# A change to a kernel

A Trainium2 kernel in Tile for eight cores. Each change is traced through the code before it is run; then its result is given, and at the end why.

## The inputs

From the reference program:

~~~python
D_MODEL = 1024
BATCH = 1
SEQ = 512
DEPTH = 2
GRID_W = 64
CTX_LEN = 256
MIX_W = D_MODEL
N_MIXERS = 4
GROUP_W = MIX_W // N_MIXERS
HEAD_DIM = 64
A_HEADS = GROUP_W // HEAD_DIM
A_KV_HEADS = A_HEADS // 2
A_WINDOW = 128
A_BLOCK = 128
B_CHUNK = 128
B_GROUPS = 4
B_GROUP_W = GROUP_W // B_GROUPS
C_POOLS = (2, 4, 8, 16)
C_GROUP_W = GROUP_W // len(C_POOLS)
D_HEADS = GROUP_W // HEAD_DIM
D_WIN_ROWS = 8
D_WIN_COLS = 16
FF_DIM = ((8 * D_MODEL + 3 * 256 - 1) // (3 * 256)) * 256
ROPE_BASE = 10000.0
NORM_EPS = 1e-6
NEG_INF = -1e30
IN_WIDTHS = (A_HEADS * HEAD_DIM, A_KV_HEADS * HEAD_DIM, A_KV_HEADS * HEAD_DIM,
             GROUP_W, GROUP_W,
             GROUP_W,
             D_HEADS * HEAD_DIM, D_HEADS * HEAD_DIM, D_HEADS * HEAD_DIM)
IN_TOTAL = sum(IN_WIDTHS)
kernel_name = "hymba_style_hybrid_dit_block"
_drawn_inputs = setup_float32
def setup_float32(seed: int = 0) -> dict:
    key = jax.random.key(0)
    ks = jax.random.split(key, 24)
    f32 = jnp.float32
    def nrm(k, shape, s):
        return jax.random.normal(k, shape, f32) * s
    D, L = D_MODEL, DEPTH
    return {
        "x": nrm(ks[0], (BATCH, SEQ, D), 1.0),
        "c": nrm(ks[1], (BATCH, D), 1.0),
        "ctx": nrm(ks[2], (BATCH, CTX_LEN, D), 1.0),
        "c_ctx": nrm(ks[3], (D,), 1.0),
        "w_mod": nrm(ks[4], (L, D, 6 * D), 0.5 * D ** -0.5),
        "b_mod": nrm(ks[5], (L, 6 * D), 0.02),
        "g_mix": 1.0 + nrm(ks[6], (L, D), 0.05),
        "g_ffn": 1.0 + nrm(ks[7], (L, D), 0.05),
        "w_in": nrm(ks[8], (L, D, IN_TOTAL), D ** -0.5),
        "w_out": nrm(ks[9], (L, MIX_W, D), MIX_W ** -0.5),
        "a_q_gain": 1.0 + nrm(ks[10], (L, HEAD_DIM), 0.05),
        "a_k_gain": 1.0 + nrm(ks[11], (L, HEAD_DIM), 0.05),
        "a_sink": nrm(ks[12], (L, A_HEADS), 0.5),
        "b_v_gain": 1.0 + nrm(ks[13], (L, GROUP_W), 0.05),
        "b_w_s": nrm(ks[14], (L, B_GROUPS, B_CHUNK, B_CHUNK), B_CHUNK ** -0.5),
        "b_b_s": 1.0 + nrm(ks[15], (L, B_GROUPS, B_CHUNK), 0.02),
        "c_w_pool": nrm(ks[16], (L, len(C_POOLS), C_GROUP_W, C_GROUP_W), C_GROUP_W ** -0.5),
        "c_scale": 1.0 + nrm(ks[17], (L, GROUP_W), 0.1),
        "d_q_gain": 1.0 + nrm(ks[18], (L, HEAD_DIM), 0.05),
        "d_k_gain": 1.0 + nrm(ks[19], (L, HEAD_DIM), 0.05),
        "d_rpb": nrm(ks[20], (L, D_HEADS, 2 * D_WIN_ROWS - 1, 2 * D_WIN_COLS - 1), 0.1),
        "w_gate": nrm(ks[21], (L, D, FF_DIM), D ** -0.5),
        "w_up": nrm(ks[22], (L, D, FF_DIM), D ** -0.5),
        "w_down": nrm(ks[23], (L, FF_DIM, D), FF_DIM ** -0.5),
    }
def setup_float32(seed=0):
    import zlib
    import numpy as np
    out = dict(_drawn_inputs(seed))
    spreads = {}
    factors = {'ctx': 2.943,
     'g_mix': 3.296,
     'g_ffn': 2.693,
     'a_q_gain': 8.0,
     'a_k_gain': 8.0,
     'a_sink': 8.0,
     'b_v_gain': 7.296,
     'b_b_s': 8.0,
     'c_scale': 3.061,
     'd_q_gain': 8.0,
     'd_k_gain': 8.0,
     'd_rpb': 39.765}
    for name, (base, spread) in spreads.items():
        noise = np.random.default_rng([zlib.crc32(name.encode()), seed]).standard_normal(out[name].shape)
        drawn = base * np.exp(spread * noise) if base else spread * noise
        out[name] = __import__('jax').numpy.asarray(drawn.astype(out[name].dtype))
    for name, factor in factors.items():
        out[name] = (out[name] * factor).astype(out[name].dtype)
    return out
def setup_inputs():
    return {k: jnp.asarray(v).astype(jnp.bfloat16) for k, v in setup_float32(0).items()}
~~~

## The kernel

This version passes the check below. Parts that the changes do not touch are left out, as marked.

~~~python
import numpy as np
import concourse.bass as bass
from concourse import mybir
BF = mybir.dt.bfloat16
F32 = mybir.dt.float32
AF = mybir.ActivationFunctionType
OP = mybir.AluOpType
AXL = mybir.AxisListType
AX = ("core_a", "core_b", "hbm")
GRP = [list(range(8))]
NEG = -1e30
def input_shard_spec():
    return {
        "x": (None, AX, None),
        "ctx": (None, AX, None),
        "c": (None, AX),
        "c_ctx": (AX,),
        "w_mod": (None, AX, None),
        "w_gate": (None, None, AX),
        "w_up": (None, None, AX),
        "w_down": (None, AX, None),
    }
def _bf(a):
    import ml_dtypes
    return np.ascontiguousarray(a.astype(ml_dtypes.bfloat16))
# ... lines 26 to 65 left out
        for (n, per, base, obase) in ((512, 64, 0, 0), (256, 32, 0, 64)):
# ... lines 67 to 85 left out
def kernel(tc, ins, outs):
    nc = tc.nc
    T = {k: nc.inline_tensor(v, name="tab_" + k) for k, v in _tables().items()}
    from contextlib import ExitStack
    with ExitStack() as es:
        W = es.enter_context(tc.sbuf_pool(name="W", bufs=1))
        A = es.enter_context(tc.sbuf_pool(name="A", bufs=1))
        A2 = es.enter_context(tc.sbuf_pool(name="A2", bufs=2))
        PB = es.enter_context(tc.psum_pool(name="PB", bufs=2))
        PP = es.enter_context(tc.psum_pool(name="PP", bufs=2))
        PC = es.enter_context(tc.psum_pool(name="PC", bufs=2))
        dram = es.enter_context(tc.tile_pool(name="dram", bufs=1, space=bass.MemoryType.DRAM))
        def big():
            return PB.tile([128, 1024], F32, name="S")
        def sp(dt=F32):
            return PP.tile([128, 512 if dt == F32 else 1024], dt, name="pt")
        def sc(dt=F32):
            return PC.tile([128, 512 if dt == F32 else 1024], dt, name="bc")
        def exch(pairs, mode, stream=None, after=()):
            with ExitStack() as st:
                for t in after:
                    st.enter_context(tc.issue_after(t.ins))
                with tc.collective(replica_groups=GRP, shared_outs=[o for o, _, _ in pairs], sems=len(pairs), stream=stream) as cc:
                    for i, (o, s, pat) in enumerate(pairs):
                        inc = cc.remote_dma_broadcast_einops(o, s, remote_sem=cc.sems[i], sizes={"j": 4} if "(j p)" in pat else None, **{mode: pat})
                    for i, (o, s, pat) in enumerate(pairs):
                        cc.wait_inc(cc.sems[i], inc, acquire=[o])
                    return cc.last_trigger
        SYNC = mybir.DependencyInfo(mybir.DependencyClass.Sync, mybir.DependencyReason.DATA)
        gate = [None]
        def ld(out, in_, eng=None):
            d = (eng or nc.sync).dma_start(out=out, in_=in_)
            if gate[0] is not None:
                tc.add_manual_dep(d.ins, gate[0].ins.name, SYNC, reason="bulk load behind the exchange")
            return d
# ... lines 121 to 124 left out
        c2 = W.tile([128, 2], BF, name="c2")
        nc.sync.dma_start(out=c2[:, 0:1], in_=ins["c"].rearrange("o d -> d o"))
        nc.scalar.dma_start(out=c2[:, 1:2], in_=ins["c_ctx"][:].rearrange("(d o) -> d o", o=1))
        wm0 = W.tile([128, 6144], BF, name="wm0", tag="wm")
        nc.sync.dma_start(out=wm0[:, 0:2048], in_=ins["w_mod"][0, :, 0:2048])
        cst = W.tile([128, 896], BF, name="cst")
        ident, ones, oblk, flip, rot = [cst[:, i * 128:(i + 1) * 128] for i in range(5)]
        sel = cst[0:4, 640:896].rearrange("p (a b) -> p a b", a=2)
        xsh = W.tile([96, 1024], BF, name="xsh")
# ... lines 134 to 136 left out
        vecr = W.tile([128, 128], BF, name="vecr")
        cs2 = W.tile([128, 2, 512], F32, name="cs2")
        cosT, sinT = cs2[:, 0, :], cs2[:, 1, :]
        pct = W.tile([128, 8], F32, name="pct")
        band = W.tile([128, 4, 96], BF, name="band")
        msk = W.tile([128, 2, 896], BF, name="msk")
        mulT, addT = msk[:, 0, :], msk[:, 1, :]
        vec2r = W.tile([16, 128], BF, name="vec2r")
        wqkv = [W.tile([128, 8, 192], BF, name=f"wqkv{l}") for l in range(2)]
        wbc = {}
        wo = {}
        wg = [W.tile([128, 8, 352], BF, name=f"wg{l}") for l in range(2)]
        wu = [W.tile([128, 8, 352], BF, name=f"wu{l}") for l in range(2)]
        wd = [W.tile([128, 3, 1024], BF, name=f"wd{l}") for l in range(2)]
        wpool = [W.tile([128, 2, 128], BF, name=f"wpool{l}") for l in range(2)]
        wsr = [W.tile([96, 4, 128], BF, name=f"wsr{l}") for l in range(2)]
        bsr = [W.tile([4, 96], BF, name=f"bsr{l}") for l in range(2)]
        rp = W.tile([15, 2, 128], BF, name="rp")
        scr = dram.tile([2 * 16 * 128], BF, name="scr")
        rT = [W.tile([128, 896], BF, name=f"rT{l}") for l in range(2)]
        skr = W.tile([128, 2, 4], BF, name="skr")
# ... lines 158 to 161 left out
        def load_qkv(l):
            wi = ins["w_in"][l].rearrange("(k p) f -> p k f", p=128)
            ld(wqkv[l][:, :, 0:64], wi[:, :, bass.ds(qoff, 64)])
            ld(wqkv[l][:, :, 64:128], wi[:, :, bass.ds(koff, 64)])
            if l:
                load_v(l)
        def load_v(l):
            ld(wqkv[l][:, :, 128:192], ins["w_in"][l].rearrange("(k p) f -> p k f", p=128)[:, :, bass.ds(voff, 64)])
        def load_uv(l):
            wbc[l] = W.tile([128, 8, 768], BF, name=f"wbc{l}", tag="wbc")
            for h in (1, 0):
                ld(wbc[l][:, :, 256 * h:256 * h + 256], ins["w_in"][l].rearrange("(k p) f -> p k f", p=128)[:, :, 512 + 256 * h:768 + 256 * h])
        def load_c(l):
            ld(wbc[l][:, :, 512:768], ins["w_in"][l].rearrange("(k p) f -> p k f", p=128)[:, :, 1024:1280])
        def load_rpb():
            nc.vector.memset(rp[:], 0.0)
            nc.gpsimd.dma_start(out=rp[:, :, 48:79], in_=ins["d_rpb"][:, bass.ds(pidG % 4, 1)].rearrange("l h a b -> (h a) l b"))
        def load_rT(l, eng):
            for r2 in range(2):
                o = l * 2048 + (1 - r2) * 128
                src = scr[o:o + 1]
                src = bass.AP(tensor=src.tensor, offset=src.offset, ap=[[1, 64], [128, 14], [1, 64]])
                ld(rT[l][r2 * 64:(r2 + 1) * 64, :].rearrange("p (m c) -> p m c", c=64), src, eng)
        def load_small(l):
            ws = ins["b_w_s"][l]
            ld(wsr[l][0:64], ws[:, bass.ds((pidS % 2) * 64, 64), :].rearrange("g p q -> p g q"))
            ld(wsr[l][64:96], ws[:, bass.ds((pidS % 4) * 32, 32), :].rearrange("g p q -> p g q"))
            ld(bsr[l][:, 0:64], ins["b_b_s"][l][:, bass.ds((pidS % 2) * 64, 64)])
            ld(bsr[l][:, 64:96], ins["b_b_s"][l][:, bass.ds((pidS % 4) * 32, 32)])
            nc.gpsimd.memset(wpool[l][:], 0.0)
            for g2 in range(2):
                ld(wpool[l][g2 * 64:(g2 + 1) * 64, :, g2 * 64:(g2 + 1) * 64],
                   ins["c_w_pool"][l].rearrange("(a b) c d -> b c a d", b=2)[g2])
        def load_out(l):
            wo[l] = W.tile([128, 8, 1024], BF, name=f"wo{l}", tag="wo")
            w = ins["w_out"][l]
            ld(wo[l][:, 4:8, :], w[256:768, :].rearrange("(k p) n -> p k n", p=128))
            for half, base in ((0, 0), (1, 768)):
                v = w[base:base + 256, :].rearrange("(R j p) n -> j R p n", R=4, j=4)
                for j in range(4):
                    ld(wo[l][half * 64:(half + 1) * 64, j, :], v[j])
        def load_gu(l):
            ld(wg[l][:], ins["w_gate"][l].rearrange("(k p) f -> p k f", p=128))
            ld(wu[l][:], ins["w_up"][l].rearrange("(k p) f -> p k f", p=128))
        def load_dn(l):
            ld(wd[l][:, 0:2, :], ins["w_down"][l][0:256].rearrange("(k p) f -> p k f", p=128))
            ld(wd[l][0:96, 2, :], ins["w_down"][l][256:352])
        nc.vector.memset(vec2r[:], 0.0)
        load_rpb()
        csr = A.tile([128, 2, 72], F32, name="csr", tag="gx")
# ... lines 212 to 216 left out
        ENG = mybir.EngineType
        es.enter_context(tc.manual_schedule(engines={ENG.PE, ENG.Activation, ENG.DVE, ENG.SP}))
        qk = {}
        for tag, Tn in (("x", 512), ("c", 256)):
            qk[tag] = [W.tile([128, Tn], BF, name=f"{a}T{tag}") for a in "qk"]
            for t in qk[tag]:
                nc.vector.memset(t[64:128], 0.0)
        one1 = W.tile([128, 64], BF, name="one1")
        nc.vector.memset(one1[:], 1.0)
        epst = W.tile([128, 1], F32, name="epst")
        nc.vector.memset(epst[:], 1e-6)
        act = nc.scalar.activation
        V = nc.vector
        mm = nc.tensor.matmul
        def lnexp():
            return nc.scalar.preload_act_table_set("natural_log_exp_and_others")
        EPS = 1e-6
        GC = float(np.sqrt(2.0 / np.pi))
        HS = [slice(0, 4), slice(4, 8)]
        last = [None]
        def send(pairs, mode, stream=None):
            last[0] = exch(pairs, mode, stream, after=[last[0]] if last[0] is not None else ())
            return last[0]
        mod = [W.tile([128, 6, 8, 2], F32, name=f"mod{l}") for l in range(2)]
        def modulation(l, wm, s0, s1):
            return mod_send(l, mod_mm(wm, s0, s1), s0, s1)
        def mod_mm(wm, s0, s1):
            n = (s1 - s0) * 8
            ps = sp()
            for i in range(n):
                m = s0 * 8 + i
                mm(ps[:, 2 * i:2 * i + 2], wm[:, m * 128:(m + 1) * 128], cs[:], start=True, stop=True)
            return ps
        def mod_send(l, ps, s0, s1):
            n = (s1 - s0) * 8
            mp = A.tile([128, 2 * n], F32, name=f"mp{l}{s0}", tag="mp")
            V.tensor_copy(mp[:], ps[:, 0:2 * n])
            mg = A.tile([128, 8, 2 * n], F32, name=f"mg{l}{s0}", tag="mg")
            return mg, send([(mg[:], mp[:], "R p f -> S p R f")], "repeat", stream="m")
        def mod_finish(l, mg, s0, s1):
            n = (s1 - s0) * 8
            md = mod[l][:, s0:s1].rearrange("p s k v -> p (s k v)")
            V.tensor_reduce(md, mg[:].rearrange("p r f -> p f r"), AXL.X, OP.add)
            mv = mod[l][:, s0:s1].rearrange("p s k v -> p (s k) v")
            b = vec[:, l * 48 + s0 * 8:l * 48 + s1 * 8].unsqueeze(2).to_broadcast([128, n, 2])
            V.tensor_add(mv, mv, b)
            for s, gb in ((1, 96), (4, 112)):
                if s0 <= s < s1:
                    v = mod[l][:, s]
                    g = vec[:, gb + l * 8:gb + l * 8 + 8].unsqueeze(2).to_broadcast([128, 8, 2])
                    V.scalar_tensor_tensor(v, v, 1.0, g, OP.add, OP.mult)
        def bc(l, s, v, n, h):
            return mod[l][:, s, 4 * h:4 * h + 4, v].unsqueeze(2).to_broadcast([128, 4, n])
        class Norm:
            def __init__(self, l, xt, n, s_sh, s_sc, tag, pads=False, early=False):
                self.l, self.xt, self.n, self.s_sh, self.s_sc, self.tag, self.pads, self.early = l, xt, n, s_sh, s_sc, tag, pads, early
                self.v = 0 if n == 64 else 1
                self.a = A.tile([128, 8, n], F32, name=f"na{self.v}")
                self.sq = A.tile([128, 8, n], BF, name=f"sq{self.v}")
                self.r = A2.tile([128, n], F32, name=f"r{self.v}")
                self.hT = A.tile([128, 8, n], BF, name=f"hT{tag}")
            def half(self, h):
                ks = HS[h]
                act(self.sq[:, ks], self.xt[:, ks], AF.Square)
                if not self.early:
                    e = nc.gpsimd if self.v == 0 else nc.vector
                    e.tensor_tensor(self.a[:, ks], self.xt[:, ks], bc(self.l, self.s_sc, self.v, self.n, h), OP.mult)
            def sums(self):
                ps = sp()
                for k in range(8):
                    mm(ps[:, 0:self.n], ones, self.sq[:, k, :], start=k == 0, stop=k == 7)
                act(self.r[:], ps[:, 0:self.n], AF.Ln, bias=epst[:])
                act(self.r[:], self.r[:], AF.Exp, scale=-0.5)
            def rb(self):
                return self.r[:].unsqueeze(1).to_broadcast([128, 4, self.n])
            def pre(self):
                for h, ks in enumerate(HS):
                    e = nc.gpsimd if self.v == 0 and h else V
                    e.tensor_tensor(self.a[:, ks], self.xt[:, ks], self.rb(), OP.mult)
            def fin(self):
                n, v = self.n, self.v
                H = [A.tile([128, 4, 16 + 8 * n], BF, name=f"H{self.tag}{h}") for h in range(2)]
# ... lines 299 to 309 left out
        vec2 = W.tile([128, 16], F32, name="vec2")
        def prep_gain(l, d):
            gq = W.tile([128, 1], F32, name=f"gq{l}")
            g2 = W.tile([128, 1], F32, name=f"g2{l}")
            V.tensor_mul(gq[:], vec2[:, 10 + l:11 + l], pct[:, 5:6])
            V.tensor_mul(g2[:], vec2[:, 12 + l:13 + l], pct[:, 6:7])
            V.tensor_add(gq[:], gq[:], g2[:])
            V.tensor_scalar_mul(gq[0:64], gq[0:64], 0.125)
            rg = W.tile([128, 128], BF, name=f"rg{l}")
            V.tensor_scalar_mul(rg[:], rot, gq[:])
            d.update(gq=gq, rg=rg)
        def prep_bias(l, d):
            TT = W.tile([128, 896], BF, name=f"TT{l}")
            e = V if l else nc.gpsimd
            e.tensor_tensor(TT[:], rT[l][:], mulT, OP.mult)
            if l:
                V.tensor_tensor(TT[:], TT[:], addT, OP.add)
            d.update(TT=TT)
        def prep_sink(l, d):
            skf = W.tile([128, 1], F32, name=f"skf{l}")
            sk = W.tile([128, 1], BF, name=f"sk{l}")
            t4 = W.tile([128, 4], F32, name=f"t4{l}")
            V.tensor_tensor(t4[:], skr[:, l, :], pct[:, 0:4], OP.mult)
            V.tensor_reduce(skf[:], t4[:], AXL.X, OP.add)
            V.tensor_add(sk[:], skf[:], pct[:, 4:5])
            d.update(sk=sk)
        def prep_bc(l, d):
            wsT = W.tile([128, 4, 96], BF, name=f"wsT{l}")
            tp = PB.tile([128, 2048], BF, name="S")
            for g in range(4):
                nc.tensor.transpose(tp[:, g * 96:(g + 1) * 96], wsr[l][:, g, :], ident[0:96, 0:96])
            nc.scalar.copy(wsT[:].rearrange("p g t -> p (g t)"), tp[:, 0:384])
            bsb = W.tile([128, 2, 96], F32, name=f"bsb{l}")
            ps = big()
            for gp in range(2):
                mm(ps[:, gp * 96:(gp + 1) * 96], sel[:, gp, :], bsr[l][:], start=True, stop=True)
            nc.scalar.copy(bsb[:].rearrange("p g t -> p (g t)"), ps[:, 0:192])
            d.update(wsT=wsT, bsb=bsb)
        class QK:
            def __init__(self, l, H, n, pr, tag):
                self.l, self.H, self.n, self.pr = l, H, n, pr
                self.ss = {}
                Tn = 8 * n
                self.ps = [big(), big()] if n == 64 else [sc()]
                self.sq = A.tile([128, Tn], BF, name=f"qsq{n}")
                self.sd = A.tile([128, Tn], F32, name=f"qsd{n}")
                self.q, self.k = qk[tag]
                if n == 64:
                    self.qn = A.tile([128, Tn], BF, name="qn")
                    self.t1 = A.tile([128, Tn], F32, name="t1")
            def p(self, i):
                return self.ps[i][:, 0:256]
            def proj(self, i, ks=range(8)):
                for k in ks:
                    mm(self.p(i), wqkv[self.l][:, k, 0:128], self.H[k // 4][:, k % 4, 8 + 256 * i:264 + 256 * i], start=k == 0, stop=k == 7)
            def square(self, i):
                c = slice(256 * i, 256 * i + 256)
                act(self.sq[:, c], self.p(i), AF.Square)
                if self.n == 64:
                    nc.scalar.copy(self.qn[:, c], self.p(i))
                    V.scalar_tensor_tensor(self.t1[:, c], self.p(i), self.pr["gq"][:], cosT[:, c], OP.mult, OP.mult)
            def sums(self, i):
                c = slice(256 * i, 256 * i + 256)
                ss = self.ss[i] = sp() if self.n == 64 else self.ps[i]
                mm(ss[:, 256:512], oblk, self.sq[:, c], start=True, stop=True)
                if self.n == 64:
                    mm(ss[:, 0:256], self.pr["rg"][:], self.qn[:, c], start=True, stop=True)
                act(self.sd[:, c], ss[:, 256:512], AF.Ln, bias=epst[:])
                act(self.sd[:, c], self.sd[:, c], AF.Exp, scale=-0.5)
            def rope(self, i):
                c = slice(256 * i, 256 * i + 256)
                t2 = A2.tile([128, 256], F32, name="t2")
                V.tensor_tensor(t2[:], self.ss[i][:, 0:256], sinT[:, c], OP.mult)
                V.tensor_tensor(self.t1[:, c], self.t1[:, c], t2[:], OP.add)
            def fin(self, i):
                c = slice(256 * i, 256 * i + 256)
                if self.n == 64:
                    V.tensor_tensor(self.k[0:64, c], self.t1[64:128, c], self.sd[64:128, c], OP.mult)
                else:
                    gq = self.pr["gq"]
                    V.scalar_tensor_tensor(self.k[0:64, c], self.p(i)[64:128], gq[64:128], self.sd[64:128, c], OP.mult, OP.mult)
            def finx(self, i):
                c = slice(256 * i, 256 * i + 256)
                (nc.gpsimd if self.l else V).tensor_tensor(self.q[0:64, c], self.t1[0:64, c], self.sd[0:64, c], OP.mult)
            def finq(self):
                V.scalar_tensor_tensor(self.q[0:64, :], self.p(0)[0:64], self.pr["gq"][0:64], self.sd[0:64, :], OP.mult, OP.mult)
        def v_proj(l, H, n, tag, late=False, v=None, mid=None):
            nt = 8 * n // 128
            ps = sc() if late else sp()
            for t in range(nt):
                if mid is not None and t == nt // 2:
                    mid()
                for k in range(8):
                    mm(ps[:, t * 64:(t + 1) * 64], H[k // 4][:, k % 4, 8 + 128 * t:136 + 128 * t],
                       wqkv[l][:, k, 128:192], start=k == 0, stop=k == 7)
            if not late:
                v = A.tile([128, nt, 64], BF, name=f"v{tag}")
            return v, lambda: V.tensor_copy(v[:].rearrange("p a b -> p (a b)"), ps[:, 0:nt * 64])
        class Att:
            def __init__(self, pr, q, kts, vts, TT, asrc, n):
                self.pr, self.q, self.kts, self.vts, self.TT, self.asrc, self.n = pr, q, kts, vts, TT, asrc, n
                self.nk = sum(w for _, w in kts)
                self.S_, self.st, self.P, self.pt, self.PT, self.D, self.rb, self.O = {}, {}, {}, {}, {}, {}, {}, {}
            def S(self, i, js=None):
                if i not in self.S_:
                    self.S_[i] = big() if self.n == 64 else sc()
                S = self.S_[i]
# ... lines 417 to 427 left out
            def mx(self, i):
                st = self.st[i] = A.tile([128, 4], F32, name=f"st{i}")
                V.tensor_reduce(st[:, 0:1], self.S_[i][:, 0:self.nk + 1], AXL.X, OP.max, negate=True)
            def ex(self, i):
                st, nk = self.st[i], self.nk
                P = self.P[i] = A2.tile([128, nk + 1], BF, name=f"P{self.n}")
                act(P[:], self.S_[i][:, 0:nk + 1], AF.Exp, bias=st[:, 0:1], accum_out=st[:, 1:2])
            def T(self, i):
                nkt = self.nk // 128
                pt = self.pt[i] = sp(BF) if self.n == 64 else PB.tile([128, 2048], BF, name="S")
                P = self.P[i]
                for kt in range(nkt):
                    nc.tensor.transpose(pt[:, kt * 128:(kt + 1) * 128], P[:, kt * 128:(kt + 1) * 128], ident)
                self.PT[i] = [A2.tile([128, nkt // 2, 128], BF, name=f"PT{self.n}{h}") for h in range(2)]
            def cp(self, i, h):
                if h >= 2:
                    pv = self.pt[i][:, 0:self.nk].rearrange("p (a b) -> p a b", b=128)
                    for g in range(2):
                        (V.tensor_copy if h == 2 else nc.scalar.copy)(self.PT[i][g][:], pv[:, 3 * g:3 * g + 3])
                    return
                nkt = self.nk // 128
                hs = slice(0, nkt // 2) if h == 0 else slice(nkt // 2, nkt)
                pv = self.pt[i][:, 0:self.nk].rearrange("p (a b) -> p a b", b=128)
                (nc.scalar.copy if h else V.tensor_copy)(self.PT[i][h][:], pv[:, hs])
            def dv(self, *js):
                for i in js:
                    V.reciprocal(self.st[i][:, 2:3], self.st[i][:, 1:2])
                for i in js:
                    D = self.D[i] = A2.tile([128, 128], BF, name="D")
                    if self.n == 64 and i >= 2:
                        act(D[:], ident, AF.Copy, scale=self.st[i][:, 2:3])
                    else:
                        V.tensor_scalar_mul(D[:], ident, self.st[i][:, 2:3])
            def pv(self, i, late=False):
                O = self.O[i] = sc() if self.n == 64 else big()
                for kt, (v, vi) in enumerate(self.vts):
                    mm(O[0:64, 0:128], v[:, vi, :], self.PT[i][2 * kt // len(self.vts)][:, kt % (len(self.vts) // 2), :], start=kt == 0, stop=kt == len(self.vts) - 1)
                mm(O[0:64, 128:256], one1[:], self.D[i][:], start=True, stop=True)
                if not late:
                    self.den(i)
            def den(self, i):
                O = self.O[i]
                rb = self.rb[i] = A2.tile([64, 128], F32, name="rb")
                (V.tensor_copy if self.n == 64 and i < 1 else nc.scalar.copy)(rb[:], O[0:64, 128:256])
            def out(self, i):
                nd = 128 // self.n
                V.tensor_tensor(self.asrc[:, i * nd:(i + 1) * nd, :], self.O[i][0:64, 0:128].rearrange("p (s t) -> p s t", s=nd),
                                self.rb[i][:].rearrange("p (s t) -> p s t", s=nd), OP.mult)
            def send(self, tag):
                att = A.tile([128, 4, self.n], BF, name=f"att{tag}", tag=f"att{self.n}")
                tr = send([(att[:], self.asrc[:], "R (j p) S t -> S (R p) j t")], "rearrange", stream="c" if self.n == 32 else None)
                return att, tr
        class Mix:
            def __init__(self, l, pr, hT, H, n):
                self.l, self.pr, self.hT, self.H, self.n = l, pr, hT, H, n
                self.o = 0 if n == 64 else 64
                self.gx = A.tile([128, 256 + 2 * n], F32, name=f"gx{n}", tag="gx")
                self.g = A.tile([128, 256 + 2 * n], F32, name=f"gv{n}", tag=f"gv{n}")
            def uv(self):
                l, n, H = self.l, self.n, self.H
                dv = 2 if n == 64 else 4
                ps = self.ps = sc()
                for k in range(8):
                    mm(ps[:, 0:256], H[k // 4][:, k % 4, bass.ds((pidT // dv) * 128 + 8, 128)], wbc[l][:, k, 256:512], start=k == 0, stop=k == 7)
                if n == 32:
                    self.u()
            def u(self):
                l, n, ps = self.l, self.n, self.ps
                for m in range(2):
                    for k in range(8):
                        mm(ps[:, 256 + m * n:256 + m * n + n], wbc[l][:, k, m * 128:(m + 1) * 128], self.hT[:, k, :], start=k == 0, stop=k == 7)
            def raw(self):
                ps = self.ps[:, 0:256 + 2 * self.n]
                nc.scalar.copy(self.gx[:], ps)
                act(self.g[:], ps, AF.Square)
            def p1(self, e):
                e.tensor_scalar(self.g[:], self.g[:], -2 * 0.044715 * GC, -2 * GC, OP.mult, OP.add)
                e.tensor_tensor(self.g[:], self.g[:], self.gx[:], OP.mult)
            def p1b(self):
                V.tensor_scalar_min(self.g[:], self.g[:], 43.0)
            def sig(self, i):
                if i == 1:
                    act(self.g[:], self.g[:], AF.Ln, bias=1.0)
                else:
                    act(self.g[:], self.g[:], AF.Exp, scale=1.0 if i == 0 else -1.0)
            def p2(self, e):
                for c in (slice(0, 256), slice(256, 256 + 2 * self.n)):
                    e.tensor_tensor(self.g[:, c], self.g[:, c], self.gx[:, c], OP.mult)
            def c(self):
                w = self.n + 16
                cps = sp() if self.n == 64 else big()
                for k in range(8):
                    mm(cps[0:w, 0:256], self.H[k // 4][:, k % 4, bass.ds(pidT * self.n, w)], wbc[self.l][:, k, 512:768], start=k == 0, stop=k == 7)
                self.cin = A.tile([w, 256], BF, name=f"cin{w - 16}")
                nc.scalar.copy(self.cin[:], cps[0:w, 0:256])
            def ln1(self):
                bs = A.tile([128, 6], F32, name=f"bst{self.n}")
                V.bn_stats(bs[:], self.g[:, 0:256])
                mv = A.tile([128, 4], F32, name=f"bmv{self.n}")
                V.bn_aggr(mv[:, 0:2], bs[:])
                self.mv = mv
            def ln2(self):
                mv = self.mv
                act(mv[:, 2:3], mv[:, 1:2], AF.Ln, bias=epst[:])
                act(mv[:, 3:4], mv[:, 2:3], AF.Exp, scale=-0.5)
            def vhat(self):
                mv = self.mv
                vh = self.vh = A.tile([128, 256], BF, name=f"vh{self.n}")
                V.tensor_scalar(vh[:], self.g[:, 0:256], mv[:, 0:1], mv[:, 3:4], OP.subtract, OP.mult)
            def pool(self):
                n, o = self.n, self.o
                pps = big()
                for g in range(4):
                    mm(pps[(g % 2) * 64:(g % 2) * 64 + 64, (g // 2) * n:(g // 2) * n + n],
                       self.cin[:, g * 64:(g + 1) * 64], band[0:n + 16, g, o:o + n], start=True, stop=True)
                pT = self.pT = A.tile([128, 2, n], BF, name=f"pT{n}")
                nc.scalar.copy(pT[:].rearrange("p a b -> p (a b)"), pps[:, 0:2 * n])
            def zp(self):
                l, n = self.l, self.n
                ops_ = (sc() if n == 64 else big())[:, 0:2 * n]
                for gp in range(2):
                    mm(ops_[:, gp * n:gp * n + n], wpool[l][:, gp, :], self.pT[:, gp, :], start=True, stop=True)
                mb = self.mb = A.tile([128, 4, n], BF, name=f"mb{n}")
                for gp in range(2):
                    act(mb[:, 2 + gp, :], ops_[:, gp * n:gp * n + n], AF.Copy, scale=vec2[:, 2 + 2 * l + gp:3 + 2 * l + gp])
            def z(self):
                l, n, o = self.l, self.n, self.o
                zv = (sp() if n == 64 else big())[:, 0:2 * n].rearrange("p (m t) -> p m t", m=2)
                for g in range(4):
                    mm(zv[(g % 2) * 64:(g % 2) * 64 + 64, g // 2, :], self.vh[:, g * 64:(g + 1) * 64],
                       self.pr["wsT"][:, g, o:o + n], start=True, stop=True)
                mb = self.mb
                zt = A.tile([128, 2, n], F32, name=f"zt{n}", tag="gx")
                for gp in range(2):
                    V.scalar_tensor_tensor(zt[:, gp, :], zv[:, gp, :], vec2[:, 6 + 2 * l + gp:7 + 2 * l + gp],
                                           self.pr["bsb"][:, gp, o:o + n], OP.mult, OP.add)
                V.tensor_tensor(mb[:, 0:2, :], zt[:], self.g[:, 256:256 + 2 * n].rearrange("p (m t) -> p m t", m=2), OP.mult)
        class Out:
            def __init__(self, l, mb, xt, n, tag):
                self.l, self.mb, self.xt, self.n = l, mb, xt, n
                self.v = 0 if n == 64 else 1
                self.x1 = A.tile([128, 8, n], F32, name=f"x1{tag}", tag=f"x1{n}")
                self.ps = [big()[:, 0:4 * n].rearrange("p (d t) -> p d t", d=4) for _ in range(2)]
            def mbpart(self, kks):
                for h in range(2):
                    for d in range(4):
                        dt = 4 * h + d
                        for kk in kks:
                            mm(self.ps[h][:, d], wo[self.l][:, kk, dt * 128:(dt + 1) * 128], self.mb[:, kk - 4, :],
                               start=kk == 6 and d == 0, stop=False, skip_group_check=True)
            def attpart(self, att, h):
                for d in range(4):
                    dt = 4 * h + d
                    for kk in range(4):
                        mm(self.ps[h][:, d], wo[self.l][:, kk, dt * 128:(dt + 1) * 128], att[:, kk, :], start=False, stop=kk == 3, skip_group_check=True)
                ks = HS[h]
                V.tensor_tensor(self.x1[:, ks], self.ps[h], bc(self.l, 2, self.v, self.n, h), OP.mult)
                V.tensor_tensor(self.x1[:, ks], self.x1[:, ks], self.xt[:, ks], OP.add)
        class FFN:
            def __init__(self, l, H, n, xt, chunks=None):
                self.l, self.H, self.n, self.xt = l, H, n, xt
                self.v = 0 if n == 64 else 1
                self.Tn = 8 * n
                self.av = A.tile([128, 3, self.Tn], BF, name=f"act{n}")
                self.x2 = A.tile([128, 8, n], F32, name="x2x" if n == 64 else "x2c")
                self.chunks = chunks or [[0, 1, 2, 3], [4, 5, 6, 7]]
                self.dst = []
                self.ps = {}
                self.t = {}
            def up(self, f, w):
                M = 128 if f < 2 else 96
                if self.n == 64:
                    p = self.ps[f, w] = sc() if w else sp()
                elif w:
                    p = self.ps[f, 1] = self.pair[:, 256:512]
                else:
                    self.pair = sc()
                    p = self.ps[f, 0] = self.pair[:, 0:256]
                wt = (wg, wu)[w][self.l]
                for k in range(8):
                    mm(p[0:M, 0:self.Tn], wt[:, k, f * 128:f * 128 + M], self.H[k // 4][:, k % 4, 8:8 + self.Tn], start=k == 0, stop=k == 7)
            def up2(self, f):
                p = [sp(), sc()]
                for h in range(2):
                    for w in range(2):
                        self.ps[f, w] = p[w]
                        for k in range(4 * h, 4 * h + 4):
                            mm(p[w][:, 0:self.Tn], (wg, wu)[w][self.l][:, k, f * 128:(f + 1) * 128], self.H[h][:, k % 4, 8:8 + self.Tn], start=k == 0, stop=k == 7)
            def silu(self, f):
                M = 128 if f < 2 else 96
                t = self.t[f] = A2.tile([128, self.Tn], BF, name=f"sg{self.n}")
                act(t[0:M], self.ps[f, 0][0:M, 0:self.Tn], AF.Silu)
            def gate(self, f):
                M = 128 if f < 2 else 96
                V.tensor_tensor(self.av[0:M, f, :], self.ps[f, 1][0:M, 0:self.Tn], self.t[f][0:M], OP.mult)
            def down(self, c, d):
                ch = self.chunks[c]
                if d == 0:
                    self.src = A.tile([128, 8, len(ch), self.n], BF, name=f"ds{self.n}{c}", tag=f"ds{self.n}{c}" if c < 2 else f"ds32{c - 2}")
                dt = ch[d]
                ps = sp() if d % 2 else sc()
                for f in range(3):
                    M = 128 if f < 2 else 96
                    mm(ps[:, 0:self.Tn], wd[self.l][0:M, f, dt * 128:(dt + 1) * 128], self.av[0:M, f, :], start=f == 0, stop=f == 2)
                (nc.scalar.copy if d % 2 else V.tensor_copy)(self.src[:, :, d, :], ps[:, 0:self.Tn].rearrange("p (s t) -> p s t", s=8))
            def a2a(self, c):
                dst = A.tile([128, 8, len(self.chunks[c]), self.n], BF, name=f"dd{self.n}{c}", tag=f"dd{self.n}{c}" if c < 2 else f"dd32{c - 2}")
                self.dst.append(dst)
                return send([(dst[:], self.src[:], "R p S d t -> S p R d t")], "rearrange",
                            stream="cd"[c] if self.n == 32 else (None, "b", "d", "e")[c])
            def reduce(self, c, dst=None):
                ch = self.chunks[c]
                n, x2, dc = self.n, self.x2, len(ch)
                ps = big()
                for r in range(8):
                    mm(ps[:, 0:dc * n], ident, self.dst[c][:, r].rearrange("p d t -> p (d t)"), start=r == 0, stop=r == 7)
                for o in range(0, dc, 4):
                    ks = slice(ch[o], ch[o] + min(4, dc))
                    m = ks.stop - ks.start
                    g = mod[self.l][:, 5, ks, self.v].unsqueeze(2).to_broadcast([128, m, n])
                    V.tensor_tensor(x2[:, ks], ps[:, o * n:(o + m) * n].rearrange("p (d t) -> p d t", d=m), g, OP.mult)
                    V.tensor_tensor(x2[:, ks] if dst is None else dst, x2[:, ks], self.xt[:, ks], OP.add)
        def warm(n, alloc=sc):
            ps = alloc()
            for _ in range(n):
                mm(ps[:, 0:512], ident, cst[:, 0:512], start=True, stop=True)
        cs = W.tile([128, 2], BF, name="cs")
# ... lines 655 to 662 left out
        xT = A.tile([128, 8, 64], F32, name="xT0")
        xTc = A.tile([128, 8, 32], F32, name="xT0c")
# ... lines 665 to 678 left out
        vec = W.tile([128, 128], F32, name="vec")
# ... lines 680 to 718 left out
        def qkv(l, Hx, Hc, hTx, pr):
# ... lines 720 to 749 left out
            vc = A.tile([128, 2, 64], BF, name="vc")
            mx = Mix(l, pr, hTx, Hx, 64)
            mx.uv()
            vts = [(vc, i) for i in range(2)]
            at = Att(pr, qx.q, [(qx.k, 512), (qc.k, 256)], [(vx, i) for i in range(4)] + vts, pr["TT"], asrc, 64)
            return at, qc, vts, mx, lambda: v_proj(l, Hc, 32, "c", True, vc)[1]()
        def attention(at, mx, vcf, f, g):
# ... lines 757 to 793 left out
            at.out(1)
            f()
            mx.ln1()
            at.pv(2)
            at.out(2)
            mx.ln2()
            mx.pool()
            mx.vhat()
            at.pv(3)
            at.out(3)
            g()
        pr = prs[0]
        prep_bias(0, pr)
        asrc = A.tile([64, 8, 64], BF, name="asrc")
        asrcc = A.tile([64, 8, 32], BF, name="asrcc")
        at, qc, vcl, mx, vcf = qkv(0, Hx, Hc, hTx, pr)
        atc = Att(pr, qc.q, [(qc.k, 256)], vcl, None, asrcc, 32)
        later = []
        def f0():
            later.append(modulation(0, wm0, 2, 6)[0])
        attention(at, mx, vcf, f0, lambda: prep_bc(0, pr))
        wm1 = W.tile([128, 6144], BF, name="wm1", tag="wm")
        def load_wm1(h):
            ld(wm1[:, h * 2048:(h + 1) * 2048], ins["w_mod"][1, :, h * 2048:(h + 1) * 2048])
        att, tra = at.send("x0")
        mx.zp()
        mx.z()
        warm(2)
        gate[0] = tra
        load_gu(0)
        ox = Out(0, mx.mb, xT, 64, "x0")
        ox.mbpart((6, 7))
        ox.mbpart((4, 5))
        mod_finish(0, later[0], 2, 6)
        atc.S(0)
        atc.S(1)
        for i in range(2):
            atc.mx(i)
            atc.ex(i)
        nx = Norm(0, ox.x1, 64, 3, 4, "x")
        for h in range(2):
            ox.attpart(att, h)
            nx.half(h)
        mxc = Mix(0, pr, hTc, Hc, 32)
        mxc.uv()
        nx.sums()
        mxc.raw()
        _, H2x, trx = nx.fin()
        gate[0] = trx
        for h in range(3):
            load_wm1(h)
        load_dn(0)
        load_rT(1, nc.sync)
        for i in range(2):
            atc.dv(i)
        mxc.p1(V)
        mxc.p1b()
        prep_gain(1, prs[1])
        prep_sink(1, prs[1])
        mxc.sig(0)
        mxc.sig(1)
        mxc.sig(2)
        mxc.p2(V)
        mxc.ln1()
        mxc.ln2()
        mxc.vhat()
        fx = FFN(0, H2x, 64, ox.x1)
        warm(10)
        fx.up2(0)
        fx.silu(0)
        for i in range(2):
            atc.T(i)
            atc.cp(i, 0)
            atc.cp(i, 1)
        fx.up(1, 0)
        fx.gate(0)
        for i in range(2):
            atc.pv(i)
            atc.out(i)
        attc, _ = atc.send("c0")
        fx.silu(1)
        prep_bias(1, prs[1])
        mxc.c()
        fx.up(1, 1)
        mps = mod_mm(wm1, 0, 6)
        mg1, _ = mod_send(1, mps, 0, 6)
        mxc.pool()
        mxc.zp()
        mxc.z()
        fx.gate(1)
        mod_finish(1, mg1, 0, 6)
        fx.up(2, 0)
        fx.silu(2)
        oc = Out(0, mxc.mb, xTc, 32, "c0")
        oc.mbpart((6, 7))
        oc.mbpart((4, 5))
        ncx = Norm(0, oc.x1, 32, 3, 4, "c")
        for h in range(2):
            oc.attpart(attc, h)
            ncx.half(h)
        lnexp()
        fx.up(2, 1)
        ncx.sums()
        fx.gate(2)
        _, H2c, trc = ncx.fin()
        gate[0] = trc
        load_qkv(1)
        load_uv(1)
        load_small(1)
        fc = FFN(0, H2c, 32, oc.x1)
        def up_x(fx, f):
            fx.up(f, 0)
            fx.silu(f)
            fx.up(f, 1)
            fx.gate(f)
        def up_c(f):
            fc.up(f, 0)
            fc.up(f, 1)
            fc.silu(f)
            fc.gate(f)
        for d in range(8):
            if d == 4:
                up_c(0)
                up_c(1)
            fx.down(d // 4, d % 4)
            if d % 4 == 3:
                fx.a2a(d // 4)
        up_c(2)
        lnexp()
        nx = Norm(1, fx.x2, 64, 0, 1, "x", True)
        fx.reduce(0)
        nx.half(0)
        for d in range(8):
            fc.down(d // 4, d % 4)
            if d % 4 == 3:
                fc.a2a(d // 4)
            if d == 1:
                fx.reduce(1)
                nx.half(1)
            elif d == 4:
                nx.sums()
        hTx, Hx, trx = nx.fin()
        warm(3)
        fc.reduce(0)
        ncx = Norm(1, fc.x2, 32, 0, 1, "c")
        ncx.half(0)
        warm(2)
        fc.reduce(1)
        ncx.half(1)
        warm(2)
        ncx.sums()
        hTc, Hc, trc = ncx.fin()
        gate[0] = trc
        load_c(1)
        load_out(1)
        load_gu(1)
        pr = prs[1]
        warm(2)
        at, _, _, mx, vcf = qkv(1, Hx, Hc, hTx, pr)
        attention(at, mx, vcf, lambda: prep_bc(1, pr), lambda: None)
        att, tra = at.send("x1")
        warm(2)
        gate[0] = tra
        load_dn(1)
        mx.zp()
        mx.z()
        warm(2)
        ox = Out(1, mx.mb, fx.x2, 64, "x1")
        ox.mbpart((6, 7))
        ox.mbpart((4, 5))
        nx = Norm(1, ox.x1, 64, 3, 4, "x")
        for h in range(2):
            ox.attpart(att, h)
            nx.half(h)
        nx.sums()
        _, H2x, trx = nx.fin()
        fx = FFN(1, H2x, 64, ox.x1, [[0, 1], [2, 3], [4, 5], [6, 7]])
        xhl = W.tile([128, 2, 2, 64], BF, name="xhl")
        gdg = W.tile([128, 2, 128], BF, name="gdg")
        with tc.issue_after(trx.ins):
            nc.gpsimd.tensor_copy(xhl[:, 0], ox.x1[:, 6:8])
            nc.gpsimd.tensor_tensor(xhl[:, 1], ox.x1[:, 6:8], xhl[:, 0], OP.subtract)
            for k in range(2):
                nc.gpsimd.tensor_scalar(gdg[:, k], ident, mod[1][:, 5, 6 + k, 0:1], None, OP.mult)
        warm(15)
        fx.up2(0)
        fx.silu(0)
        fx.gate(0)
        for f in range(1, 3):
            up_x(fx, f)
        gate[0] = None
        ogs = []
        xbs = []
        def red(c):
            xbs.append(A2.tile([128, 2, 64], BF, name="xb"))
            fx.reduce(c, xbs[c][:])
        def fin(c):
            tp = sc(BF)
            for k in range(2):
                nc.tensor.transpose(tp[0:64, k * 128:(k + 1) * 128], xbs[c][:, k, :], ident)
            osrc = A2.tile([64, 256], BF, name="osrc")
            nc.scalar.copy(osrc[:], tp[0:64, 0:256])
            og = W.tile([64, 8, 256], BF, name=f"og{c}", tag=("wm", "wo", "wbc")[c])
            send([(og[:], osrc[:], "R p f -> S p R f")], "repeat", stream="opq"[c])
            ogs.append(og)
        def fin3():
            ps = tok
            osrc = A.tile([64, 256], BF, name="osrc3")
            for k in range(2):
                for r in range(8):
                    mm(ps[k][0:64, 0:128], fx.dst[3][:, r, k, :], gdg[:, k, :], start=False, stop=r == 7)
                V.tensor_copy(osrc[:, k * 128:(k + 1) * 128], ps[k][0:64, 0:128])
            og = W.tile([64, 8, 256], BF, name="og3", tag="wg0")
            send([(og[:], osrc[:], "R p f -> S p R f")], "repeat", stream="r")
            ogs.append(og)
        for c in range(4):
            fx.down(c, 0)
            if c == 3:
                red(0)
            fx.down(c, 1)
            fx.a2a(c)
        red(1)
        fin(0)
        red(2)
        fin(1)
        tok = [sp(), big()]
        for k in range(2):
            for i in range(2):
                mm(tok[k][0:64, 0:128], xhl[:, i, k, :], ident, start=i == 0, stop=False)
        fin(2)
        fin3()
        for c in (0, 2, 1, 3):
            og = ogs[c]
            ld(outs[0][0].rearrange("(r t) d -> t r d", r=8)[:, :, c * 256:(c + 1) * 256], og[:], nc.scalar if c == 3 else None)
~~~

## The check

Each version is built for the chip and then run in the instruction-level simulator with its race detector on. The run must end, and the outputs must be finite and agree with the reference within bounds. A version can fail by a data race, a semaphore race, a deadlock, NaN or inf, wrong values, a read of memory that it has not written, or a refusal by the build. The simulator fills memory that was never written with NaN and refuses most reads of bytes that still belong to an earlier tile. Tile gives a tile its slot at its first write; tiles of one tag take their slots in the order in which the code first writes them, while other ready work may be reordered; a deadlock over slots is found when the kernel is built.

## Change 1, to the kernel above

~~~diff
--- before.py
+++ after.py
@@ -991,7 +991,7 @@
             tp = sc(BF)
             for k in range(2):
                 nc.tensor.transpose(tp[0:64, k * 128:(k + 1) * 128], xbs[c][:, k, :], ident)
-            osrc = A2.tile([64, 256], BF, name="osrc")
+            osrc = A.tile([64, 256], BF, name=f"osrc{c}")
             nc.scalar.copy(osrc[:], tp[0:64, 0:256])
             og = W.tile([64, 8, 256], BF, name=f"og{c}", tag=("wm", "wo", "wbc")[c])
             send([(og[:], osrc[:], "R p f -> S p R f")], "repeat", stream="opq"[c])
~~~

### Trace

1. The diff has one hunk, in `fin(c)`. The pool of `osrc` goes from `A2` (bufs=2, tag `osrc`) to `A` (bufs=1, tags `osrc0`, `osrc1`, `osrc2`). The shape stays [64, 256] BF, which is 512 bytes per partition. PSUM, semaphores, streams and indices are untouched.

2. Callers: `fin(0)`, `fin(1)`, `fin(2)`, each once. Before, c=0 took slot 0, c=1 slot 1, and c=2 took slot 0 again after the send of c=0 had released it. After, each call has its own bytes. Is any name taken already? `fin3` uses `osrc3`; the other printed A tags do not begin with `osrc`. No collision.

3. Who writes the bytes before the read? `nc.scalar.copy(osrc[:], tp[0:64, 0:256])` writes all 64 rows and 256 columns, and `send([(og[:], osrc[:], ...` then reads exactly that. ScalarE reads bf16 from PSUM and writes bf16 into SBUF, which is legal. The write-before-read dependency is on the same tile, as before.

4. Does losing the c=2 slot wait expose anything? That wait guarded only the old `osrc` slot 0. The send order still comes from `after=[last[0]]`, and the `og` slots keep their `wm`, `wo`, `wbc` tags. `tp = sc(BF)` still rotates over two PC slots with its own releases. No race or slot cycle follows: a tag with one tile has no predecessor.

5. Space: `A` gains 3×512 = 1536 and `A2` loses 2×512 = 1024, a net +512 bytes per partition. A [64, 256] tile costs its bytes on every partition. Is the kernel near the limit? The Trainium skill's SBUF page gives 224 KiB active less 16 KiB of descriptor scratch, about 208 KiB, or 212992 bytes. The sum is due in bytes, small tiles rounded to 32.

6. `W`, large tags: wm 12288, wo 16384, wbc 12288, wg 11264, wu 11264, wd 12288, wqkv 6144; together 81920. Tables: cst 1792, xsh 2048, vecr 256, cs2 4096, pct 32, band 768, msk 3584, vec2r 256; 12832. Per layer: wpool 1024, wsr 2048, bsr 384, rp 512, rT 3584, skr 32, TT 3584, rg 512, wsT 1536, bsb 1536, mod 768; 15520. The rest: q/k tiles 3072, one1 128, vec 512, vec2 64, xhl 512, gdg 512, and c2, cs, epst, gq, g2, skf, sk, t4 at 32 each, 416; 5216. `W` = 115488.

7. `A`: gx 1536, mp 384, mg 3072, na 3072, sq 1536, hT 1536, Hx 8448, Hc 4352 make 23936. qsq 1536, qsd 3072, qn 1024, t1 2048, v 768, st 128, att 768, gv 2816 make 12160, running 36096. cin 1024, bst and bmv 128, vh 1024, pT 384, mb 768, x1 3072, act 4608, x2 3072 make 14080, running 50176. ds 12288, dd 12288, xT0 and xT0c 3072, asrc and asrcc 1536, osrc3 512 make 29696. `A` = 79872.

8. `A2` before: r 768, t2 2048, P64 3136, P32 1088, PT64 3072, PT32 1024, sg 3072, D 512, rb 1024, xb 512, osrc 1024 = 17280.

9. Total before: 115488 + 79872 + 17280 = 212640, which is 352 bytes under 212992. This agrees with a passing build provided the omitted lines hold little or no further SBUF storage. After: 212640 + 512 = 213152, which is 160 bytes over. A tile in the omitted lines can only widen the excess or leave it as it is.

10. Can sharing absorb the 512 bytes? `osrc{c}` has no `tag=`, so its tag is its name, and each tag in a bufs=1 pool holds its own slot. All three pools stay open through the one `ExitStack`, so nothing overlaps in address. The old two slots leave `A2` and are already counted. The residual doubt is the exact limit, which the page gives as approximate, and the rounding of small tiles.

11. Forecast: the data flow is sound and ordering is only loosened harmlessly. The one fault is space: the printed tiles alone come to 213152 bytes against 212992. Allocation fails before any instruction runs, so a build refusal for lack of SBUF is met first.

Verdict before the run: the build refuses it (chance of passing: 21 in 100).

### Result

The version was refused by the build.

~~~text
ValueError: Not enough space for pool "A2" with 15.875 kb per partition, max_allocated=0 in MemoryType.SB. There was 15.5625 kb per partition left
Pool allocated at kernel.py:93
~~~

## Trying a fix

Step 9 found this excess. The message's 15.875 kb is `A2` without `osrc` (17280 - 1024 = 16256 bytes); 15.5625 kb (15936) is left after `A` took three 512-byte tags, so 320 are missing. The repair keeps separate slots, on three idle `A` tags.

~~~diff
--- before.py
+++ after.py
@@ -992,5 +992,5 @@
             for k in range(2):
                 nc.tensor.transpose(tp[0:64, k * 128:(k + 1) * 128], xbs[c][:, k, :], ident)
-            osrc = A.tile([64, 256], BF, name=f"osrc{c}")
+            osrc = A.tile([64, 256], BF, name=f"osrc{c}", tag=("sq0", "gx", "vh64")[c])
             nc.scalar.copy(osrc[:], tp[0:64, 0:256])
             og = W.tile([64, 8, 256], BF, name=f"og{c}", tag=("wm", "wo", "wbc")[c])
~~~

`sq0`, `gx` and `vh64` hold 1024, 1536 and 512 bytes, so no slot grows. `A` gives back 1536 bytes: 17472 are left against the 16256 that `A2` needs. The last earlier readers are in `nx.sums()` and `mx.z()` of layer 1, before any `fin(c)`, and no later tile takes these tags. The new slot waits point only backwards, so a cycle is unlikely. A further fault hidden by the refusal is the small remaining risk. Chance of passing: 93 in 100.

The patched version passed the check.

The run confirms that the allocation fits and that the reused slots bring no race, deadlock or wrong value; it was not run on a chip. The patch cures the shortage: the bytes are really shared. It keeps one slot per call and gives up only fresh bytes, so each copy also waits for its tag's earlier readers. By the arithmetic, sharing one 512-byte tag would do (not run). That no left-out line reads those tiles later was assumed.

## Why change 1 failed

The rule, from the message and the code's pools: the slots of all SBUF pools open at once must fit one partition together. `W`, `A` and `A2` open in that order, so `A2` is refused although it shrank: `A` took the space first. Before the change `A2` needed 17280 bytes and 17472 were left. Those 192 bytes protected the passing kernel, and a net growth of 512 uses them up.

On a chip. The build refuses this version, so no program exists and nothing reaches a chip.

The trace in hindsight. The forecast was right, by the right cause. Steps 5 to 9 decided it: the net 512 bytes set against a sum in bytes. The `A2` figure of step 8 is confirmed exactly by the message.

The printed tiles gave 160 bytes over; the message gives 320. The other 160 are likely tiles in left-out lines or a slightly lower limit, and the message does not say which. The true spare before was 192 bytes, not the 352 of the printed sum. Step 9 rested on left-out lines and on the approximate 208 KiB; the refusal settles both doubts as far as the verdict needs. The patched version passed with the three buffers on tags that `A` already held, which agrees with space being the one fault.

To carry over. When a tile moves from a rotating tag to one name per call in a nearly full kernel, compare slots before and after over all open SBUF pools, in bytes. The pool that the message names may be the one that shrank, because it is allocated last.
